# A change to a kernel

A Trainium2 kernel in Tile. Each change is traced through the code before it is run; then its result is given, and at the end why.

## The inputs

From the reference program:

~~~python
D_MODEL = 2048
BATCH = 1
SEQ = 256
DEPTH = 1
CHUNK = 64
Q_BLOCK = 128
D_PLE = 256
EPS = 1e-6
POOL_WIDTH = D_MODEL // 2
POOL_WINDOWS = (2, 4, 8, 16)
POOL_GROUPS = len(POOL_WINDOWS)
POOL_GROUP_WIDTH = POOL_WIDTH // POOL_GROUPS
V_HEAD = 128
MLA_HEADS = (D_MODEL // 2) // V_HEAD
MLA_WIDTH = MLA_HEADS * V_HEAD
QK_NOPE = 128
QK_ROPE = 64
QK_HEAD = QK_NOPE + QK_ROPE
Q_LORA = 512
KV_LORA = 512
ROPE_THETA = 10000.0
MIX_WIDTH = POOL_WIDTH + MLA_WIDTH
IN_COLS = POOL_WIDTH + Q_LORA + KV_LORA + QK_ROPE
PEER_HEADS = 8
PEER_NKEYS = 128
PEER_EXPERTS = PEER_NKEYS * PEER_NKEYS
PEER_DKEY = 256
PEER_HALF = PEER_DKEY // 2
PEER_TOPK = 16
PEER_TOK_BLOCK = 128
kernel_name = "hybrid_pool_mla_peer_ple"
_drawn_inputs = setup_inputs
def setup_inputs(seed: int = 0) -> dict:
    key = jax.random.key(seed)
    ks = jax.random.split(key, 24)
    f32 = jnp.float32
    def nrm(k, shape, scale):
        return jax.random.normal(k, shape, f32) * scale
    def gain(k, n):
        return 1.0 + 0.02 * jax.random.normal(k, (DEPTH, n), f32)
    x = jax.random.normal(ks[0], (BATCH, SEQ, D_MODEL), f32)
    p = jax.random.normal(ks[1], (DEPTH, BATCH, SEQ, D_PLE), f32)
    offs = jax.random.randint(ks[2], (BATCH, 1), 0, 4096, dtype=jnp.int32)
    positions = offs + jnp.arange(SEQ, dtype=jnp.int32)[None, :]
    return {
        "x": x,
        "p": p,
        "positions": positions,
        "mix_norm_gain": gain(ks[3], D_MODEL),
        "w_in": nrm(ks[4], (DEPTH, D_MODEL, IN_COLS), D_MODEL ** -0.5),
        "w_pool": nrm(ks[5], (DEPTH, POOL_GROUPS, POOL_GROUP_WIDTH, POOL_GROUP_WIDTH), POOL_GROUP_WIDTH ** -0.5),
        "pool_scale": 1.0 + 0.1 * jax.random.normal(ks[6], (DEPTH, POOL_WIDTH), f32),
        "q_lat_gain": gain(ks[7], Q_LORA),
        "kv_lat_gain": gain(ks[8], KV_LORA),
        "w_uq": nrm(ks[9], (DEPTH, Q_LORA, MLA_HEADS * QK_HEAD), Q_LORA ** -0.5),
        "w_ukv": nrm(ks[10], (DEPTH, KV_LORA, MLA_HEADS * (QK_NOPE + V_HEAD)), KV_LORA ** -0.5),
        "q_norm_gain": gain(ks[11], QK_HEAD),
        "k_norm_gain": gain(ks[12], QK_HEAD),
        "w_out": nrm(ks[13], (DEPTH, MIX_WIDTH, D_MODEL), MIX_WIDTH ** -0.5),
        "ffn_norm_gain": gain(ks[14], D_MODEL),
        "w_pq": nrm(ks[15], (DEPTH, D_MODEL, PEER_HEADS * PEER_DKEY), D_MODEL ** -0.5),
        "sub_k1": nrm(ks[16], (DEPTH, PEER_HEADS, PEER_NKEYS, PEER_HALF), PEER_HALF ** -0.5),
        "sub_k2": nrm(ks[17], (DEPTH, PEER_HEADS, PEER_NKEYS, PEER_HALF), PEER_HALF ** -0.5),
        "expert_u": nrm(ks[18], (DEPTH, PEER_EXPERTS, D_MODEL), D_MODEL ** -0.5),
        "expert_v": nrm(ks[19], (DEPTH, PEER_EXPERTS, D_MODEL), PEER_HEADS ** -0.5),
        "ple_norm_gain": gain(ks[20], D_MODEL),
        "w_ple_gate": nrm(ks[21], (DEPTH, D_MODEL, D_MODEL), D_MODEL ** -0.5),
        "w_ple_proj": nrm(ks[22], (DEPTH, D_PLE, D_MODEL), D_PLE ** -0.5),
    }
def setup_inputs(seed=0):
    import zlib
    import numpy as np
    out = dict(_drawn_inputs(seed))
    spreads = {}
    factors = {'mix_norm_gain': 3.13,
     'q_lat_gain': 8.0,
     'kv_lat_gain': 6.905,
     'q_norm_gain': 8.0,
     'k_norm_gain': 7.628,
     'ffn_norm_gain': 14.696,
     'ple_norm_gain': 64.0}
    for name, (base, spread) in spreads.items():
        noise = np.random.default_rng([zlib.crc32(name.encode()), seed]).standard_normal(out[name].shape)
        drawn = base * np.exp(spread * noise) if base else spread * noise
        out[name] = __import__('jax').numpy.asarray(drawn.astype(out[name].dtype))
    for name, factor in factors.items():
        out[name] = (out[name] * factor).astype(out[name].dtype)
    return out
~~~

## The kernel

This version passes the check below. Parts that the changes do not touch are left out, as marked.

~~~python
from collections import deque
import numpy as np
import concourse.bass as bass
import concourse.tile as tile
from concourse import mybir
F32 = mybir.dt.float32
F32R = mybir.dt.float32r
BF16 = mybir.dt.bfloat16
I32 = mybir.dt.int32
U32 = mybir.dt.uint32
AF = mybir.ActivationFunctionType
OP = mybir.AluOpType
AX = mybir.AxisListType
PSUM = bass.MemoryType.PSUM
DRAM = bass.MemoryType.DRAM
P = 128
T = 256
D = 2048
KT = D // P
EPS = 1e-6
NH = 8
NE = 128
TOPK = 16
NEG = -3.0e38
MASK = -1.0e30
CAPS = (32, 10, 22, 10, 23)
CLASSES = len(CAPS)
TILE0 = tuple(sum(CAPS[:c]) for c in range(CLASSES))
BLOCKS = ((0, 1), (0,), (0,), (1,), (1,))
SINGLE = (2, 4)
NT = sum(CAPS)
# ... lines 32 to 41 stand in the diff
ROPE_THETA = 10000.0
class Feed:
    def __init__(self, nc, pool, units, loads=2, splits=2, on_pool=()):
        self.nc, self.pool, self.units = nc, pool, units
        self.loads, self.splits, self.on_pool = loads, splits, on_pool
        self.raw = {}
        self.parts = [(u, i) for u, (_, cols, parts, _) in enumerate(units) for i in range(parts)]
        self.ready = deque()
        self.n_load = self.n_split = self.n_got = 0
        self.end = len(units)
        self.scale = {}
    def load(self, upto):
        while self.n_load < min(upto + 1, self.end):
            src, cols, parts, by_part = self.units[self.n_load]
            if callable(src):
                self.raw[self.n_load] = src()
# ... lines 58 to 61 left out
            if by_part:
                for i in range(parts):
                    self.nc.scalar.dma_start(raw[:, i * w:(i + 1) * w], src[:, i * w:(i + 1) * w])
            else:
                self.nc.sync.dma_start(raw[:, :cols], src)
            self.raw[self.n_load] = raw
            self.n_load += 1
    def split(self, upto):
        while self.n_split < min(upto + 1, len(self.parts)):
            u, i = self.parts[self.n_split]
            if u >= self.end:
                break
            self.load(u)
            _, cols, parts, _ = self.units[u]
            w = cols // parts
            r = self.raw[u][:, i * w:(i + 1) * w]
            hi = self.pool.tile([P, 1024], F32R, name="hi", tag="hi")
            lo = self.pool.tile([P, 1024], F32R, name="lo", tag="lo")
            scale = self.scale[u]() if u in self.scale else None
            if scale is None:
                self.nc.scalar.copy(hi[:, :w], r)
                eng = self.nc.gpsimd if self.n_split in self.on_pool else self.nc.vector
                eng.tensor_tensor(lo[:, :w], r, hi[:, :w].bitcast(F32), op=OP.subtract)
            else:
                self.nc.scalar.activation(hi[:, :w], r, AF.Copy, scale=scale)
                self.nc.vector.scalar_tensor_tensor(lo[:, :w], r, scale, hi[:, :w].bitcast(F32),
                                                    op0=OP.mult, op1=OP.subtract)
            self.ready.append((hi[:, :w], lo[:, :w], w))
            self.n_split += 1
    def get(self):
        u, _ = self.parts[self.n_got]
        self.load(u + self.loads)
        self.split(self.n_got + self.splits)
        self.n_got += 1
        return self.ready.popleft()
def emit(tc, a):
# ... lines 98 to 101 left out
    def open_pool(**kw):
        cm = tc.tile_pool(bufs=1, **kw)
        return cm, cm.__enter__()
    def close(*cms):
        for cm in cms:
            cm.__exit__(None, None, None)
    const_cm, const = open_pool(name="const")
    strm_cm = tc.tile_pool(name="stream", bufs=3)
    strm = strm_cm.__enter__()
    ps_cm = tc.tile_pool(name="ps", bufs=8, space=PSUM)
    psp = ps_cm.__enter__()
# ... lines 113 to 117 left out
        return psp.tile([P, 512], F32, name="bank", tag="bank")
    units = []
    def unit(src, cols=2048, parts=2, by_part=False):
        units.append((src, cols, parts, by_part))
# ... lines 122 to 125 left out
            unit(a["w_in_kv"][c, g], 1152)
    for c in range(3):
        unit(a["w_uq"][c])
    for c in range(4):
        unit(a["w_ukv"][c])
    for c in range(2):
        for g in range(4):
            unit(a["w_in_p"][c, g])
    unit(a["w_pool"])
    for half in range(2):
        for n in range(4):
            for g in (2 * half, 2 * half + 1):
                unit(a["w_out"][n, g])
    for j in range(16):
        unit(a["w_pq"][j])
# ... lines 141 to 152 stand in the diff
        if START <= j < START + BETWEEN:
            of_scale[len(units)] = lambda n=j - START: vst["scale"](n)
            unit(lambda t=order[j - START]: vst["load"](*t))
    for n in range(4):
# ... lines 157 to 168 stand in the diff
            unit(a["w_gate"][n, g])
    feed = Feed(nc, strm, units)
    feed.end = held
    feed_v = Feed(nc, strm, [(lambda c=c, i=i: vst["load"](c, i), D, 2, False) for c, i in order[BETWEEN:]], loads=3,
                  on_pool=ON_POOL)
    feed.scale = of_scale
    feed_v.scale = {u: (lambda n=u + BETWEEN: vst["scale"](n)) for u in range(len(feed_v.units))}
    side = deque()
    def hook(n=1):
        for _ in range(n):
            if side:
                side.popleft()()
    def flush():
        while side:
            side.popleft()()
    def mm3(ps, ah, al, bh, bl, start, stop):
        pe.matmul(ps, ah, bh, start=start, stop=False)
        pe.matmul(ps, ah, bl, start=False, stop=False)
        pe.matmul(ps, al, bh, start=False, stop=stop)
    def split_scaled(hi, lo, src, scale):
        act.activation(hi, src, AF.Copy, scale=scale)
        dve.scalar_tensor_tensor(lo, src, scale, f32(hi), op0=OP.mult, op1=OP.subtract)
    def split(hi, lo, src):
        act.copy(hi, src)
        dve.tensor_tensor(lo, src, f32(hi), op=OP.subtract)
    def evac_scaled(dst, ps, scale):
        act.activation(dst, ps, AF.Copy, scale=scale)
    def tok_mm(kts, n, lhs, psl, after=None, t_major=False):
        lh, ll = lhs
        kts = list(kts)
        i = 0
        part = 0
        while i < len(kts):
            wh, wl, w = feed.get()
# ... lines 203 to 205 left out
            order = [(j, t) for j in range(k) for t in range(2)]
            if t_major:
                order = [(j, t) for t in range(2) for j in range(k)]
            for j, t in order:
# ... lines 210 to 214 left out
            (after or hook)(*((part,) if after else ()))
            part += 1
    def feat_mm(bh, bl, ps, after):
        for i in range(2):
            wh, wl, _ = feed.get()
# ... lines 220 to 230 left out
    h = [fr.tile([P, D], F32, name=f"h{t}") for t in range(2)]
    f1_cm, f1 = open_pool(name="front1")
    gx = f1.tile([P, 64 + T], F32, name="gx", tag="qkr", bufs=2)
    sp.dma_start(gx, a["gains_x0"])
    warm = f1.tile([P, 512], F32, name="warm", tag="junk", bufs=2)[:, 0:8]
# ... lines 236 to 241 left out
    def load_x(g):
        xr = f1.tile([P, 4, T], F32, name="xr", tag="xr", bufs=2)
# ... lines 244 to 249 left out
    def split_x(g, xr):
        for i in range(4):
            kt = 4 * g + i
            src = gx[:, 64:] if kt == 0 else xr[:, i, :]
            split_scaled(xH[:, kt, :], xL[:, kt, :], src, g_mix[:, kt:kt + 1])
# ... lines 255 to 264 left out
    def rsqrt_mean(dst, ss, n, tmp_pool):
        w = dst.shape[-1]
        v = tmp_pool.tile([P, 8], F32, name="rs_v", tag="rs_v", bufs=4)
        dve.tensor_scalar(v[:, :w], ss, 1.0 / n, EPS, op0=OP.mult, op1=OP.add)
        pool.tensor_tensor(dst, v[:, :w], nhalf[:, :w], op=OP.pow)
    zp = [f1.tile([P, 1024], F32, name=f"zp{t}", tag="zp", bufs=2) for t in range(2)]
# ... lines 271 to 274 left out
    def junk(n, dt=F32):
        return f1.tile([P, 512], F32, name="junk", tag="junk", bufs=2)[:, :n]
# ... lines 277 to 288 left out
    tok_mm(range(KT), 512, (xH, xL), psl, after=after_q)
# ... lines 290 to 301 left out
    zrow = f1.tile([P, 512], F32, name="zrow", tag="junk", bufs=2)[0:1, :T]
# ... lines 303 to 311 left out
    zl = [f1.tile([P, 1024], F32, name=f"zl{t}", tag="xr", bufs=2) for t in range(2)]
# ... lines 313 to 315 left out
    def x_norm():
        for t in range(2):
            dve.tensor_reduce(ss1[:, t:t + 1], ssx[:, t, :], axis=AX.X, op=OP.add)
        rsqrt_mean(rstd1, ss1, D, f1)
# ... lines 320 to 339 left out
    def tables(t):
# ... lines 341 to 355 left out
        sincos.append(sc)
    side.append(lambda: lat_stats(0))
    for cb in range(4):
        side.append(lambda cb=cb: lat_T(cb))
    side.append(lambda: tables(0))
    side.append(lambda: tables(1))
    for t in range(2):
        for q in (0, 2):
            side.append(lambda t=t, q=q: (x_stats(t, q), x_stats(t, q + 1)))
    side.append(x_norm)
# ... lines 366 to 379 left out
    for cb in range(4, 8):
        side.append(lambda cb=cb: lat_T(cb))
    lat_norm(0)
    side.append(lambda: (lat_stats(1), kr_stats()))
    side.append(lambda: lat_norm(1))
# ... lines 385 to 392 left out
    qrT = f1.tile([P, 4, T], F32, name="qrT", tag="xr", bufs=2)
    krT = f1.tile([P, 4, T], F32, name="krT", tag="xr", bufs=2)
# ... lines 395 to 398 left out
    qkr = [f1.tile([P, 2, NH, 64], F32, name=f"qkr{t}", tag="qkr", bufs=2) for t in range(2)]
    qr = [x[:, 0] for x in qkr]
    kr = [x[:, 1] for x in qkr]
    def rotary(dst, src, t, nh):
# ... lines 403 to 408 left out
        lo, hi = slice(0, 32), slice(32, 64)
        dve.tensor_tensor(t1[:, :, lo], src[:, :, lo], cb, op=OP.mult)
        dve.tensor_tensor(t1[:, :, hi], src[:, :, hi], cb, op=OP.mult)
        dve.tensor_tensor(t2[:, :, lo], src[:, :, hi], sb, op=OP.mult)
        dve.tensor_tensor(t2[:, :, hi], src[:, :, lo], sb, op=OP.mult)
        dve.tensor_tensor(dst[:, :, lo], t1[:, :, lo], t2[:, :, lo], op=OP.subtract)
        dve.tensor_tensor(dst[:, :, hi], t1[:, :, hi], t2[:, :, hi], op=OP.add)
# ... lines 416 to 433 left out
    def k_rot(t):
        kr1 = f1.tile([P, 1, 64], F32, name="krope", tag="krope", bufs=2)
# ... lines 436 to 439 left out
    for t in range(2):
        side.extend([lambda t=t: q_stats(t, 0), lambda t=t: q_stats(t, 1), lambda t=t: q_norm(t),
# ... lines 442 to 448 left out
    def head_T(j, nope, which):
        dst, gcol, src, rsrc, rdst = ((qT, 0, q3s, qr, qrT), (kT, 1, kvs, kr, krT))[which]
        pt = bank()
        if nope:
            for i in range(2):
                for t in range(2):
                    pe.transpose(pt[:, i * T + t * P:i * T + (t + 1) * P], src[t][:, 2 * j + i, 0:128], ident)
# ... lines 456 to 462 left out
    for t in range(2):
        side.extend([lambda t=t: k_stats(t, 0), lambda t=t: k_stats(t, 1), lambda t=t: k_norm(t),
                     lambda t=t: k_rot(t)])
    for j in range(4):
        for which in range(2):
            side.append(lambda j=j, which=which: (head_T(j, True, which), head_T(j, False, which)))
# ... lines 469 to 475 left out
    def softmax(s, out, mx, sm):
        dve.tensor_reduce(mx, s, axis=AX.X, op=OP.max)
# ... lines 478 to 482 left out
    def scores(j):
        sb = []
        for i in range(2):
# ... lines 486 to 496 left out
            sb.append((o0, o1))
        pp = f1.tile([P, 768], F32, name="pp", tag="qkr", bufs=2)
        for i in range(2):
            mx = f1.tile([P, 2], F32, name="mx", tag="mx", bufs=4)
            sm = f1.tile([P, 2], F32, name="sm", tag="sm", bufs=4)
            softmax(sb[i][0], pp[:, 384 * i:384 * i + P], mx[:, 0:1], sm[:, 0:1])
            softmax(sb[i][1], pp[:, 384 * i + P:384 * (i + 1)], mx[:, 1:2], sm[:, 1:2])
        probs[j] = pp
    pTs = {}
    def probs_T(j):
        pp = probs.pop(j)
        for i in range(2):
            pt = bank()
            for b in range(3):
                pe.transpose(pt[:, b * P:(b + 1) * P], pp[:, 384 * i + b * P:384 * i + (b + 1) * P], ident)
# ... lines 512 to 514 left out
    def heads_out(j):
# ... lines 516 to 523 left out
        split(yH[:, 8 + 2 * j:10 + 2 * j, :].rearrange("p a b -> p (a b)"),
# ... lines 525 to 528 left out
    for c in range(8):
# ... lines 530 to 533 left out
        split(dH[:, c, :], dL[:, c, :], pt[:, :T])
# ... lines 535 to 537 left out
    for i in range(2):
        wh, wl, _ = feed.get()
# ... lines 540 to 551 left out
    def w_out_half(half, n, after=None):
# ... lines 553 to 557 left out
    for j in range(4):
        def after_heads(part, j=j):
            if part == 1:
                probs_T(j)
            elif part == 3:
# ... lines 563 to 569 left out
    gt_cm, gt = open_pool(name="gt", side="right")
# ... lines 571 to 577 left out
    over = gt.tile([P, 4], F32, name="over")
# ... lines 579 to 583 left out
    sel_cm, sel = open_pool(name="sel", side="right")
# ... lines 585 to 592 left out
    hd = dramp.tile([2, P, D], F32, name="hd")
# ... lines 594 to 611 left out
    for n in range(4):
        w_out_half(1, n)
        if n < 3:
            side.extend([lambda n=n: h_T(n, 0), lambda n=n: h_T(n, 1), lambda n=n: h_stats(n)])
    flush()
    def h_end(step):
# ... lines 618 to 620 left out
        else:
            h_stats(3)
            for t in range(2):
                dve.tensor_reduce(ss2[:, t:t + 1], ssh[:, t, :], axis=AX.X, op=OP.add)
                sp.dma_start(hd[t], h[t])
            rsqrt_mean(rstd2, ss2, D, f2)
    ones = f2.tile([P, P], F32, name="ones")
    pool.memset(ones, 1.0)
    def make_R():
        pt = bank()
        for t in range(2):
            dg = f2.tile([P, P], F32, name="dg", tag="dg", bufs=2)
# ... lines 633 to 635 left out
    def make_xn(kt):
        dve.tensor_tensor(hg[:, kt, :], hg[:, kt, :], R, op=OP.mult)
        split(xnH[:, kt, :], xnL[:, kt, :], hg[:, kt, :])
# ... lines 639 to 646 left out
    def top16(vals, idx, src, n):
        rest = sel.tile([P, 256], F32, name="rest", tag="rest", bufs=2)
        dve.max(vals[:, 0:8], src)
        dve.match_replace(rest[:, :n], vals[:, 0:8], src, NEG)
        dve.max(vals[:, 8:16], rest[:, :n])
        dve.max_index(idx[:, 0:8], vals[:, 0:8], src)
        dve.max_index(idx[:, 8:16], vals[:, 8:16], rest[:, :n])
    def select_keys(t, hh, half):
        top16(v12[t][:, half, hh, :], i12[t][:, half, hh, :], ssb[t][:, hh, half, :], P)
    def select_pairs(t, hh):
        cand = sel.tile([P, TOPK, TOPK], F32, name="cand", tag="cand", bufs=2)
# ... lines 658 to 666 left out
    def lookup(t, half, h0):
        hs = slice(h0, h0 + 4)
        eq = sel.tile([P, 4 * TOPK, TOPK], F32, name="eq", tag="eq", bufs=1)
# ... lines 670 to 674 left out
        dve.tensor_reduce(e12[t][:, half, hs, :].rearrange("p h k -> p (h k)"), eq, axis=AX.X, op=OP.add)
    gate = {}
    def gates(t):
        g = sel.tile([P, NH, TOPK], F32, name="g", tag="g", bufs=2)
        sm = sel.tile([P, NH], F32, name="gsm", tag="gsm", bufs=2)
        dve.tensor_tensor(g, vs[t], vs[t][:, :, 0:1].to_broadcast([P, NH, TOPK]), op=OP.subtract)
        act.activation(g, g, AF.Exp)
        dve.tensor_reduce(sm, g, axis=AX.X, op=OP.add)
# ... lines 683 to 685 left out
    def slots_T(t):
# ... lines 687 to 692 left out
        rest = sel.tile([P, P], F32, name="grest", tag="grest")
        part = sel.tile([P, P], BF16, name="gpart", tag="gpart")
        dve.tensor_copy(rest, pt[:, 2 * P:3 * P])
        for i in range(3):
            dve.tensor_copy(part, rest)
            if i < 2:
                dve.tensor_copy(gT[:, i, ts, :], part[:, :, None].to_broadcast([P, P, 2]))
                dve.tensor_tensor(rest, rest, part, op=OP.subtract)
# ... lines 701 to 704 left out
    def key_scores(j):
# ... lines 706 to 711 left out
        if j % 4 == 3:
# ... lines 713 to 716 left out
            for hh in (h0, h0 + 1):
                for t in range(2):
                    side.extend([lambda t=t, hh=hh: select_keys(t, hh, 0), lambda t=t, hh=hh: select_keys(t, hh, 1),
                                 lambda t=t, hh=hh: select_pairs(t, hh)])
    for j in range(16):
        ps = bank()
        def after_pq(part, j=j):
            if j == 0:
                h_end(0)
            else:
                key_scores(j - 1)
                hook()
        feat_mm(hgH, hgL, ps, after_pq)
        qp = f2.tile([P, T], F32, name="qp", tag="qp", bufs=2)
# ... lines 731 to 734 left out
        elif j == 1:
# ... lines 736 to 740 left out
    st = {"tiles": 0, "groups": 0, "wk": None, "CB": None, "n_used": 0, "n_list": 0, "oh": deque(),
          "pace": 0.0, "vp": None, "asked": 0, "due": deque()}
    cms = {}
    onehots = {}
    def open_wk():
        close(sel_cm)
        cms["wk"], st["wk"] = open_pool(name="wk", side="right")
        cms["B"], pB = open_pool(name="actB", side="right")
# ... lines 749 to 751 left out
    def group_hots(g):
        wk = st["wk"]
        onehots[g] = []
        sh = [P, 2, 64, 2]
        for u in range(2):
            tk = 4 * g + 2 * u
            oo = wk.tile([P, 4, 2, P], BF16, name="oo", tag="oo", bufs=3)
            m1 = wk.tile([P, 2, P], BF16, name="m1", tag="m1")
# ... lines 760 to 765 left out
            for i in range(2):
                evac_scaled(oo[:, 2, i], m1[:, i], gT2[:, tk + i:tk + i + 1])
                onehots[g].append((oo[:, 3, i], [oo[:, k, i] for k in range(3)]))
    def group(g):
# ... lines 770 to 776 left out
            m = min(max(st["tiles"] - base, 0), 64)
# ... lines 778 to 781 left out
        st["groups"] += 1
    def u_done(j, ps):
        C = CA if j < 64 else st["CB"]
        dst = C[:, j % 64, :]
        c = 4 * st["groups"]
        if c < T:
            act.activation(dst[:, c:], ps[:, c:T], AF.Gelu_apprx_tanh)
        if c > 0:
            tmp = st["wk"].tile([P, T], F32, name="gl", tag="gl")
            act.activation(tmp[:, :c], ps[:, :c], AF.Gelu_apprx_tanh)
            dve.tensor_tensor(dst[:, :c], tmp[:, :c], dst[:, :c], op=OP.mult)
        st["tiles"] += 1
    coef_rows = (coefD[1:1 + P * N0, :].rearrange("(p i) t -> p i t", i=N0),
                 coefD[1 + P * N0:, :].rearrange("(p i) t -> p i t", i=NE - N0))
    spans = deque([(8 * i, 8 * i + 8) for i in range(15)] + [(120, 124), (124, 126), (126, 127), (127, 128)])
    def write_coefs(eng):
        lo, hi = spans.popleft()
        C, b = (CA, 0) if lo < 64 else (st["CB"], 64)
        rows, r = (coef_rows[0], 0) if lo < N0 else (coef_rows[1], N0)
        eng.dma_start(rows[:, lo - r:hi - r, :], C[:, lo - b:hi - b, :])
    def kept(n, name):
        return st["wk"].tile([P, n], F32, name=name, tag="oo", bufs=3)
    def ring(shape, dt, name):
        return st["vp"].tile(shape, dt, name=name, tag="lt", bufs=3)
    def used(lo, hi, b):
        if "used" not in st:
            ut = kept(512, "used")
            st["used"] = ut[:, 0:2 * P].rearrange("p (b i) -> p b i", b=2)
            st["k1"] = ut[:, 2 * P:3 * P].bitcast(BF16).rearrange("p (k c) -> p k c", c=2)
            pool.iota(st["k1"], pattern=[[1, P], [0, 2]], base=1, channel_multiplier=0,
                      allow_small_or_imprecise_dtypes=True)
        C, o = (CA, 0) if lo < 64 else (st["CB"], 64)
        nz = gT.rearrange("p a t c -> p (a t c)")[:, :(hi - lo) * P].rearrange("p (i t) -> p i t", t=P)
        tc.keep_in_program_order(dve.tensor_single_scalar(
            nz, C[:, lo - o:hi - o, b * P:(b + 1) * P], 0.0, op=OP.not_equal))
        tc.keep_in_program_order(dve.tensor_reduce(st["used"][:, b, lo:hi], nz, axis=AX.X, op=OP.add))
        st["n_used"] = hi
    def open_vp():
# ... lines 820 to 826 stand in the diff
        st["cb"] = ct[:, 0:CLASSES * P].rearrange("p (c i) -> p c i", c=CLASSES)
        st["tot"] = e1T.rearrange("p (c i) k -> p c (i k)", c=4)
        st["tot4"] = e2T.rearrange("p (c i) k -> p c (i k)", c=4)[:, 0]
        st["ones"], st["tri"] = ct[:, 6 * P:6 * P + 1], ct[:, 7 * P:8 * P]
        pool.memset(st["cb"], 0.0)
        pool.memset(st["ones"], 1.0)
        pool.memset(st["tri"], 1.0)
        pool.affine_select(out=st["tri"], in_=st["tri"], compare_op=OP.is_gt, fill=0.0, base=0,
                           pattern=[[1, P]], channel_multiplier=-1)
        lt = kept(512, "lf")
        st["lf"] = lt[:, 0:2 * NL].rearrange("p (a n) -> p a n", a=2)
        st["lohi"] = lt[:, 2 * NL:2 * NL + 2 * P].bitcast(BF16).rearrange("p (a i c) -> p a i c", a=2, c=2)
    def classes(s):
        lo, hi = STAGES[s:s + 2]
        w = hi - lo
        m = st["used"][:, :, lo:hi]
        cf = ring([P, 2, P], F32, "cf")
        one = gT2.rearrange("p (b i) -> p b i", b=2)[:, :, :w]
        st["cf"] = [cf[:, 0, :w], m[:, 0], one[:, 0], m[:, 1], one[:, 1]]
        st["pos"] = cf[:, 1, :w]
        dve.tensor_scalar(one, m, 1.0, None, op0=OP.is_equal)
        dve.tensor_scalar(m, m, 0.0, None, op0=OP.is_gt)
        dve.tensor_tensor(cf[:, 0, :w], m[:, 0], m[:, 1], op=OP.mult)
        dve.tensor_tensor(m, m, cf[:, 0:1, :w].to_broadcast([P, 2, w]), op=OP.subtract)
        dve.tensor_tensor(one, one, m, op=OP.mult)
        dve.tensor_tensor(m, m, one, op=OP.subtract)
        dve.tensor_copy(st["cb"][:, 0, lo:hi], cf[:, 0, :w])
        for b in range(2):
            dve.tensor_copy(st["cb"][:, 1 + 2 * b, lo:hi], m[:, b])
            dve.tensor_copy(st["cb"][:, 2 + 2 * b, lo:hi], one[:, b])
    def total(c):
        return st["tot"][:, c] if c < 4 else st["tot4"]
    def totals(s):
        tt = bank()
        for c in range(CLASSES):
            pe.matmul(tt[:, c:c + 1], st["cb"][:, c], st["ones"], start=True, stop=True)
        act.copy(st["tot"], tt[:, 0:4, None].to_broadcast([P, 4, P]))
        act.copy(st["tot4"], tt[:, 4:5].to_broadcast([P, P]))
    def ranks(s):
        lo, hi = STAGES[s:s + 2]
        st["rank"] = bank()
        w = hi - lo
        for c in range(CLASSES):
            r = st["rank"][:, c * w:(c + 1) * w]
            pe.matmul(r, st["tri"], st["cb"][:, c, lo:hi], start=True, stop=False)
            pe.matmul(r, total(c), st["tri"][:, lo:hi], start=False, stop=True)
    def places(s):
        lo, hi = STAGES[s:s + 2]
        w = hi - lo
        pos = st["pos"]
        okt = ring([P, 2, P], F32, "ok")
        ok, tmp = okt[:, 0, :w], okt[:, 1, :w]
        for c in range(CLASSES):
# ... lines 880 to 886 stand in the diff
            if c:
                dve.tensor_tensor(pos, pos, tmp, op=OP.add)
        dve.tensor_scalar(pos, pos, -1.0, None, op0=OP.add)
    def places2(s):
        lo, hi = STAGES[s:s + 2]
        w = hi - lo
        lt = ring([P, 2, P], I32, "lhi")
        lhi = lt[:, :, :w]
        dve.tensor_copy(lhi[:, 1], st["pos"])
        dve.tensor_single_scalar(lhi[:, 0], lhi[:, 1], P - 1, op=OP.bitwise_and)
        dve.tensor_single_scalar(lhi[:, 1], lhi[:, 1], 7, op=OP.arith_shift_right)
        dve.tensor_copy(st["lohi"][:, :, :w], lhi[:, :, :, None].to_broadcast([P, 2, w, 2]))
        st["list"] = bank()
    def places3(s):
        cf = st["cf"]
        for c in (0, 2, 3, 4):
# ... lines 903 to 910 stand in the diff
            sh = [P, 4, n // 2, 2]
# ... lines 912 to 918 stand in the diff
        dve.tensor_tensor(pairs(oh[:, 0]), pairs(oh[:, 0]),
# ... lines 920 to 928 stand in the diff
            st["n_list"] += 1
    def list_end(s):
        into_list(s)
        out = st["list"][:, :2 * NL].rearrange("p (a n) -> p a n", a=2)
        if s == 0:
            dve.tensor_copy(st["lf"], out)
        else:
            dve.tensor_tensor(st["lf"], out, st["lf"], op=OP.add)
    def indices(i):
        v1, i2 = st["lf"][:, 0, :NT], st["lf"][:, 1, :NT]
        rows = ring([P, 2, NT], F32, "rows")
        rv, rc = rows[:, 0], rows[:, 1]
        late = ring([P, NT], F32, "late")
        dve.scalar_tensor_tensor(rv, v1, float(P), i2, op0=OP.mult, op1=OP.add)
        dve.tensor_scalar(rv, rv, -float(P), 0.0, op0=OP.add, op1=OP.max)
        dve.tensor_scalar(late, i2, float(NE - 2 * N0), float((P - 1) * N0), op0=OP.mult, op1=OP.add)
        dve.scalar_tensor_tensor(late, v1, N0 + 0.5, late, op0=OP.is_gt, op1=OP.mult)
        dve.scalar_tensor_tensor(rc, i2, float(N0), v1, op0=OP.mult, op1=OP.add)
        dve.tensor_tensor(rc, rc, late, op=OP.add)
        for b, seg in enumerate((rc[:, TILE0[1]:TILE0[3]], rc[:, TILE0[3]:NT])):
            dve.tensor_scalar(seg, seg, 2.0, float(b), op0=OP.mult, op1=OP.add)
        dve.tensor_copy(vst["idx"][i], rows)
    def set_flag():
        dve.tensor_reduce(over[:, 3:4], over[:, 0:3], axis=AX.X, op=OP.max)
        pt = bank()
        pe.matmul(pt[0:1, 0:1], over[:, 3:4], over[:, 3:4], start=True, stop=True)
# ... lines 955 to 968 stand in the diff
        else:
            raw = strm.tile([P, D], F32, name="raw", tag="raw")
        vst["n"] += 1
        pool.indirect_dma_start(out=raw, out_offset=None, in_=a["V"],
                                in_offset=bass.IndirectOffsetOnAxis(ap=row(c, i, 0), axis=0))
        return raw
    vst["load"] = load_v
    half_rows = coefD.rearrange("r (b t) -> (r b) t", b=2)
    def coef_load(c, i):
# ... lines 978 to 985 stand in the diff
    def coef_split(cr):
        n = vst["ready"]
        vst["ready"] += 1
        ch = st["vp"].tile([P, T], F32R, name="ccH", tag="ccH", bufs=3)
        if order[n][0] in SINGLE:
            scales[n] = st["vp"].tile([P, 1], F32, name="cs", tag="cs", bufs=4)
            dve.tensor_reduce(scales[n], cr, axis=AX.X, op=OP.add)
            dve.tensor_single_scalar(ch[:, :P], cr, 0.0, op=OP.not_equal)
            return ch, None
        w = cr.shape[-1]
        cl = st["vp"].tile([P, T], F32R, name="ccL", tag="ccL", bufs=3)
        split(ch[:, :w], cl[:, :w], cr)
        return ch, cl
    def scale_of(n):
        while vst["ready"] <= n:
            while not crs:
                hook()
            ccs.append(coef_split(crs.popleft()))
        return scales.get(n)
    vst["scale"] = scale_of
    crs, ccs, acc = deque(), deque(), [None, None]
    turns = [[j for j, (c, _) in enumerate(order) if t in BLOCKS[c]] for t in range(2)]
    def first_coefs():
        while spans[0][0] < STAGES[1]:
            write_coefs(sp)
        crs.extend(coef_load(*order[n]) for n in range(3))
    def last_tile(after):
        ch, cl = ccs.popleft()
        parts = [feed_v.get() for _ in range(2)]
# ... lines 1015 to 1021 left out
    def v_tile(n, f, after=lambda i: None):
        c = order[n][0]
        if n + 3 < NT:
            crs.append(coef_load(*order[n + 3]))
        scale_of(min(n + 1, NT - 1))
        ch, cl = ccs.popleft()
        for i in range(2):
            vh, vl, _ = f.get()
            for t in BLOCKS[c]:
                if acc[t] is None:
                    acc[t] = [bank() for _ in range(4)]
                ts = slice(t * P, (t + 1) * P) if c == 0 else slice(0, P)
                for q in range(2):
                    ns = slice(512 * q, 512 * (q + 1))
                    out, begin, end = acc[t][2 * i + q], n == turns[t][0], n == turns[t][-1]
                    if cl is None:
                        pe.matmul(out, ch[:, ts], vh[:, ns], start=begin, stop=False)
                        pe.matmul(out, ch[:, ts], vl[:, ns], start=False, stop=end)
                    else:
                        mm3(out, ch[:, ts], cl[:, ts], vh[:, ns], vl[:, ns], start=begin, stop=end)
# ... lines 1042 to 1048 stand in the diff
    for j in range(NE):
        ps = bank()
        if j == 0:
            def after_u0(part):
                key_scores(15)
            feat_mm(xnH, xnL, ps, after_u0)
            close(f2_cm, f_cm)
            cms["A"], pA = open_pool(name="actA")
            CA = pA.tile([P, 64, T], F32, name="CA")
            for t in range(2):
                side.append(lambda t=t: decode(t))
                for half in range(2):
                    for h0 in (0, 4):
                        side.append(lambda t=t, half=half, h0=h0: lookup(t, half, h0))
                side.append(lambda t=t: gates(t))
                side.append(lambda t=t: slots_T(t))
            side.append(open_wk)
            side.append(lambda: group_hots(0))
            for g in range(64):
                side.append(lambda g=g: group(g))
                if g + 1 < 64:
                    side.append(lambda g=g: group_hots(g + 1))
# ... lines 1071 to 1073 left out
        if st["groups"] == 64:
            while st["asked"] < 120 and st["asked"] + 8 <= j + 1:
                for b in range(2):
                    side.append(lambda lo=st["asked"], b=b: used(lo, lo + 8, b))
                st["asked"] += 8
                if st["asked"] in STAGES:
                    st["due"].append(STAGES.index(st["asked"]) - 1)
            if j % 2 == 0 and spans[0][1] + 2 <= st["tiles"]:
                write_coefs(sp)
            if st["vp"] is None and spans[0][0] >= 64 and st["n_used"] >= 64:
                open_vp()
            if st["vp"] is not None and st["due"]:
                s = st["due"].popleft()
                side.extend(stage_tasks(s))
                if s == 0:
                    side.extend([lambda: indices(0), first_coefs])
        if j == NE - 2:
            side.extendleft(lambda b=b: used(120, 127, b) for b in range(2))
        u_hook()
        if START <= j < START + BETWEEN:
            v_tile(j - START, feed, lambda i: u_hook() if i else None)
    flush()
    feed.load(held - 1)
# ... lines 1097 to 1103 stand in the diff
    def proj(n, between=lambda: None):
        psl = [bank(), bank()]
        wh, wl, _ = feed.get()
        for kt in range(2):
            for t in range(2):
                ts, ns = slice(t * P, (t + 1) * P), slice(512 * kt, 512 * (kt + 1))
                mm3(psl[t], pH[:, kt, ts], pL[:, kt, ts], wh[:, ns], wl[:, ns], start=kt == 0, stop=kt == 1)
            if kt == 0:
                between()
        for t in range(2):
            yield lambda t=t: act.copy(pp[t][:, 512 * n:512 * (n + 1)], psl[t])
# ... lines 1115 to 1140 stand in the diff
        h2 = [pl.tile([P, D], F32, name=f"h2{t}") for t in range(2)]
        for t in range(2):
# ... lines 1143 to 1159 stand in the diff
            feed.load(held + 1)
    def tail(acc, pl, h2, last, filler):
        sse = pl.tile([P, 2, 4], F32, name="sse")
        ss3 = pl.tile([P, 2], F32, name="ss3")
        rstd3 = pl.tile([P, 2], F32, name="rstd3")
        gH = s2.tile([P, KT, T], F32R, name="gH", tag="yH")
        gL = s2.tile([P, KT, T], F32R, name="gL", tag="yL")
        def add_values(n, ts=range(2)):
            for t in ts:
                hs = h2[t][:, 512 * n:512 * (n + 1)]
                dve.tensor_tensor(hs, acc[t][n], hs, op=OP.add)
        def h2_stats(n):
            for t in range(2):
                jk = pl.tile([P, 512], F32, name="junk3", tag="junk3", bufs=2)
                act.activation(jk, h2[t][:, 512 * n:512 * (n + 1)], AF.Square, accum_out=sse[:, t, n:n + 1])
# ... lines 1175 to 1185 left out
        def rstd():
            for t in range(2):
                dve.tensor_reduce(ss3[:, t:t + 1], sse[:, t, :], axis=AX.X, op=OP.add)
            rsqrt_mean(rstd3, ss3, D, pl)
# ... lines 1190 to 1192 left out
        in_order = tc.manual_schedule(engines={mybir.EngineType.PE, mybir.EngineType.DVE, mybir.EngineType.Activation})
        in_order.__enter__()
# ... lines 1195 to 1197 left out
        for n in range(4):
# ... lines 1199 to 1201 left out
            if n == 0:
                in_order.__exit__(None, None, None)
            for t in range(2):
                for q in range(2 if n == 3 else 1):
                    w = 256 if n == 3 else 512
                    o = pl.tile([P, 512], F32, name="o", tag="o", bufs=4)[:, :w]
                    cs = slice(512 * n + w * q, 512 * n + w * (q + 1))
                    act.activation(o, psl[t][:, w * q:w * (q + 1)], AF.Sigmoid, scale=rstd3[:, t:t + 1])
                    dve.tensor_tensor(o, o, pp[t][:, cs], op=OP.mult)
                    dve.tensor_tensor(o, o, h2[t][:, cs], op=OP.add)
                    (sp if n == 3 and t == 1 and q == 1 else act).dma_start(a["out"][t * P:(t + 1) * P, cs], o)
    def last_adds(add_values):
        def after(t):
            if t == 0:
                feed.split(feed.n_got)
            for n in range(2):
                add_values(n, [t])
            if t == 1:
                feed.split(feed.n_got + 1)
        last_tile(after)
    tail(acc, pl, h2, last_adds, lambda: proj_all(3))
    close(e_cm)
    def all_values():
        fb_cm, fb = open_pool(name="fb", side="right")
# ... lines 1226 to 1234 left out
        for rows, i0 in ((coef_rows[0], 0), (coef_rows[1], N0)):
            with tc.For_i(0, rows.shape[1], 1) as j:
                raw = fb.tile([P, D], F32, name="fraw")
# ... lines 1238 to 1240 left out
                vh = fb.tile([P, D], F32R, name="fvh")
                vl = fb.tile([P, D], F32R, name="fvl")
                split(vh, vl, raw)
                ch = fb.tile([P, T], F32R, name="fch")
                cl = fb.tile([P, T], F32R, name="fcl")
                split(ch, cl, cr)
# ... lines 1247 to 1256 left out
    with tc.If(n_over > 0):
# ... lines 1258 to 1260 left out
        for n in range(4):
            for g in range(4):
                again.append((a["w_gate"][n, g], 2048, 2, False))
# ... lines 1264 to 1270 left out
    close(cms["V"], cms["wk"], gt_cm, s2_cm, dram_cm, ps_cm, strm_cm, const_cm)
# ... lines 1272 to 1278 left out
    return np.ascontiguousarray(m.reshape(4, 2, P, T).transpose(2, 1, 0, 3), dtype=np.float32)
def _layout(inp):
# ... lines 1281 to 1288 left out
    d = {
# ... lines 1290 to 1293 left out
        "gains_x0": c(np.concatenate([
            col(i["mix_norm_gain"][0], 16), col(i["ffn_norm_gain"][0], 16), col(i["ple_norm_gain"][0], 16),
            col(i["q_lat_gain"][0], 4), col(i["kv_lat_gain"][0], 4), col(i["pool_scale"][0], 8), x.T[0:P]], axis=1)),
        "rope_gain": c(np.broadcast_to(np.stack([i["q_norm_gain"][0, 128:], i["k_norm_gain"][0, 128:]])[None],
                                       (P, 2, 64))),
        "nope_gain": c(np.stack([i["q_norm_gain"][0, :128], i["k_norm_gain"][0, :128]], axis=1)),
# ... lines 1300 to 1318 left out
def kernel(**inputs):
# ... lines 1320 to 1326 left out
    aps["out"] = nc.dram_tensor("out_h", (T, D), F32, kind="ExternalOutput").ap()
    with tile.TileContext(nc, schedule_with_timeline_sim=True) as tc:
        with tc.manual_schedule(engines={mybir.EngineType.SP}):
            emit(tc, aps)
    r = _run(nc, [{f"in_{k}": v for k, v in arrays.items()}], core_ids=[0])
    return r.results[0]["out_h"].reshape(1, T, D)
~~~

## The check

Each version is built for the chip and then run in the instruction-level simulator with its race detector on. The run must end, and the outputs must be finite and agree with the reference within bounds. A version can fail by a data race, a semaphore race, a deadlock, NaN or inf, wrong values, a read of memory that it has not written, or a refusal by the build. The simulator fills memory that was never written with NaN and refuses most reads of bytes that still belong to an earlier tile. Tile gives a tile its slot at its first write; tiles of one tag take their slots in the order in which the code first writes them, while other ready work may be reordered; a deadlock over slots is found when the kernel is built.

## Change 1, to the kernel above

~~~diff
--- before.py
+++ after.py
@@ -32,10 +32,10 @@
 ROWS = NE * P
 STAGES = (0, 96, 120, 128)
 N0 = STAGES[1]
-EARLY = {1: 6, 2: 15}
+EARLY = (0, 6, 15, 0, 0)
 BETWEEN = 11
 START = 116
-FREE = 17
+H2 = 21
 ON_POOL = (1, 2)
 NL = NT + NT % 2
 WINDOWS = (2, 4, 8, 16)
@@ -141,12 +141,6 @@
     vst = {"n": 0, "ready": 0}
     scales = {}
     order = [(2, i) for i in range(BETWEEN)]
-    rest = {1: 0, 2: BETWEEN}
-    while any(rest[c] < EARLY[c] for c in rest):
-        for c in rest:
-            if rest[c] < EARLY[c]:
-                order.append((c, rest[c]))
-                rest[c] += 1
     of_scale = {}
     for j in range(NE):
         unit(a["U"][j])
@@ -157,12 +151,12 @@
         if n == 3:
             held = len(units)
         unit(a["w_proj"][n], 1024, 1)
-    todo = [[EARLY.get(c, 0), CAPS[c] - (c == 0)] for c in range(CLASSES)]
-    total = [n - k for k, n in todo]
-    while any(k < n for k, n in todo):
-        c = max(range(CLASSES), key=lambda c: (todo[c][1] - todo[c][0]) / total[c])
-        order.append((c, todo[c][0]))
-        todo[c][0] += 1
+    for lows, highs in (((0, 0, BETWEEN, 0, 0), EARLY), (EARLY, (CAPS[0] - 1,) + CAPS[1:])):
+        todo = [[lo, hi] for lo, hi in zip(lows, highs)]
+        while any(k < n for k, n in todo):
+            c = max(range(CLASSES), key=lambda c: (todo[c][1] - todo[c][0]) / max(highs[c] - lows[c], 1))
+            order.append((c, todo[c][0]))
+            todo[c][0] += 1
     order.append((0, CAPS[0] - 1))
     for n in range(4):
         for g in range(4):
@@ -820,7 +814,8 @@
         close(cms["A"])
         cms["V"], vp = open_pool(name="vp")
         st["vp"] = vp
-        st["pr"] = vp.tile([P, 2 * T], F32, name="pr")
+        st["pp"] = [vp.tile([P, D], F32, name=f"pp{t}") for t in range(2)]
+        st["pr"] = st["pp"][1][:, :2 * T]
         sp.dma_start(st["pr"], a["pT"])
         vst["idx"] = [vp.tile([P, 2, NT], I32, name=f"idx{i}") for i in range(2)]
         ct = kept(512, "ct").bitcast(BF16)
@@ -880,7 +875,7 @@
             r = st["rank"][:, c * w:(c + 1) * w]
             cf = st["cf"][c]
             dve.scalar_tensor_tensor(ok, r, CAPS[c] * P - 0.5, cf, op0=OP.is_lt, op1=OP.mult)
-            if c in EARLY and s > 0:
+            if s > 0:
                 dve.scalar_tensor_tensor(ok, r, EARLY[c] * P - 0.5, ok, op0=OP.is_gt, op1=OP.mult)
             dve.tensor_tensor(cf, cf, ok, op=OP.subtract)
             dve.scalar_tensor_tensor(tmp if c else pos, r, TILE0[c] * P + 1.0, ok, op0=OP.add, op1=OP.mult)
@@ -903,8 +898,7 @@
             dve.tensor_tensor(cf[1], cf[1], cf[c], op=OP.add)
         dve.tensor_reduce(over[:, s:s + 1], cf[1], axis=AX.X, op=OP.max)
     def columns(s, k):
-        if s < 2:
-            into_list(s)
+        into_list(s, 1)
         j = k - STAGES[s]
         lohi = st["lohi"]
         def among(a, n):
@@ -912,7 +906,7 @@
             return (iotab[:, :n].rearrange("p (i c) -> p i c", c=2)[:, None].to_broadcast(sh),
                     a[:, :, None, :].to_broadcast(sh))
         ol = ring([P, 4, P], BF16, "ol")
-        oh = st["vp"].tile([P, 2, 4, NL], BF16, name="oh", tag="oh", bufs=2)
+        oh = st["vp"].tile([P, 2, 4, NL], BF16, name="oh", tag="oh", bufs=3)
         dve.tensor_tensor(pairs(ol), *among(lohi[:, 0, j:j + 4], P), op=OP.is_equal)
         dve.tensor_tensor(pairs(oh[:, 0]), *among(lohi[:, 1, j:j + 4], NL), op=OP.is_equal)
         dve.tensor_scalar(oh[:, 1], oh[:, 0], i2col, None, op0=OP.mult)
@@ -920,9 +914,9 @@
                           st["k1"][:, k:k + 4, None, :].to_broadcast([P, 4, NL // 2, 2]), op=OP.mult)
         for i in range(4):
             st["oh"].append((ol[:, i], oh[:, :, i]))
-    def into_list(s):
+    def into_list(s, keep=0):
         out = st["list"][:, :2 * NL].rearrange("p (a n) -> p a n", a=2)
-        while st["oh"]:
+        while len(st["oh"]) > 4 * keep:
             ol, oh = st["oh"].popleft()
             k = st["n_list"]
             pe.matmul(out, ol, oh, start=(k == STAGES[s]), stop=(k == STAGES[s + 1] - 1))
@@ -955,14 +949,14 @@
         dve.tensor_copy(flag, pt[0:1, 0:1])
     def stage_tasks(s):
         lo, hi = STAGES[s:s + 2]
-        out = [lambda f=f: f(s) for f in (classes, totals, ranks, places, places2, places3)]
+        out = [lambda f=f: f and f(s) for f in (classes, None, totals, None, ranks, None, places, places2, places3)]
         for k in range(lo, hi, 4):
             out.append(lambda k=k: columns(s, k))
-        out.append(lambda: list_end(s))
+        out += [lambda: None, lambda: list_end(s)]
         return out
     def row(c, i, which):
         n = TILE0[c] + i
-        return vst["idx"][0 if i < EARLY.get(c, 0) else 1][:, which, n:n + 1]
+        return vst["idx"][0 if i < EARLY[c] else 1][:, which, n:n + 1]
     def load_v(c, i):
         if vst["n"] < BETWEEN + 3 or vst["n"] % 2:
             raw = st["vp"].tile([P, D], F32, name="vraw", tag="vraw", bufs=3)
@@ -978,8 +972,8 @@
         w = T if c == 0 else P
         cr = st["vp"].tile([P, T], F32, name="cr", tag="cr", bufs=4)
         src = coefD if c == 0 else half_rows
-        if i < EARLY.get(c, 0):
-            src = src[0:2 * (1 + P * N0), :]
+        if i < EARLY[c]:
+            src = src[0:(1 if c == 0 else 2) * (1 + P * N0), :]
         pool.indirect_dma_start(out=cr[:, :w], out_offset=None, in_=src,
                                 in_offset=bass.IndirectOffsetOnAxis(ap=row(c, i, 1), axis=0))
         return cr[:, :w]
@@ -1042,7 +1036,7 @@
             after(i)
     CA = None
     def u_hook(*_):
-        st["pace"] += 1.75 if st["wk"] and st["groups"] < 64 else 1.0
+        st["pace"] += 1.75 if st["wk"] and st["groups"] < 64 else 1.25
         while st["pace"] >= 1.0:
             hook()
             st["pace"] -= 1.0
@@ -1097,7 +1091,7 @@
     while spans:
         write_coefs(sp)
     vp = st["vp"]
-    pp = [vp.tile([P, D], F32, name=f"pp{t}") for t in range(2)]
+    pp = st["pp"]
     pH = vp.tile([P, 2, T], F32R, name="pH")
     pL = vp.tile([P, 2, T], F32R, name="pL")
     split(pH.rearrange("p a b -> p (a b)"), pL.rearrange("p a b -> p (a b)"), st["pr"])
@@ -1115,26 +1109,14 @@
     def proj_all(n):
         for f in proj(n):
             f()
-    s = len(STAGES) - 2
     feed_v.load(2)
-    in_order = tc.manual_schedule(engines={mybir.EngineType.PE, mybir.EngineType.DVE, mybir.EngineType.Activation})
-    in_order.__enter__()
-    proj_all(0)
     for b in range(2):
         used(127, 128, b)
-    classes(s)
-    out = list(proj(1, lambda: totals(s)))
-    feed_v.split(0)
-    for f in out:
-        f()
-    out = list(proj(2, lambda: ranks(s)))
-    places(s)
-    places2(s)
-    feed_v.split(1)
-    columns(s, 120)
-    columns(s, 124)
-    for f in out:
-        f()
+    for n in range(3):
+        proj_all(n)
+        feed_v.split(n)
+    side.extend(stage_tasks(2))
+    side.append(lambda: indices(1))
     close(cms["B"])
     e_cm, pl = open_pool(name="ple", side="right")
     def load_h2(pl):
@@ -1143,17 +1125,10 @@
             sp.dma_start(h2[t], hd[t])
         return h2
     for j in range(BETWEEN, NT - 1):
-        v_tile(j, feed_v)
-        if j == BETWEEN:
-            list_end(s)
-            indices(1)
-        elif j == FREE + 8:
-            places3(s)
-        elif j == NT // 2:
+        v_tile(j, feed_v, lambda i: hook())
+        if j == NT // 2:
             set_flag()
-        if j == FREE:
-            in_order.__exit__(None, None, None)
-        if j == FREE + 4:
+        if j == H2:
             h2 = load_h2(pl)
         elif j == NT - 6:
             feed.end = len(units)
~~~

### Trace

1. Hunks in order.
- Constants: `EARLY` becomes `(0, 6, 15, 0, 0)`; `FREE` goes; `H2 = 21`.
- The early part of `order` moves into a two-phase loop.
- `open_vp`: `pp` is allocated here; `pr` becomes a view `pp[1][:, :512]`.
- `places`: the `is_gt` mask at `s > 0` now covers all classes.
- `columns`/`into_list`: `keep=1`; tag `oh` goes from bufs 2 to 3; tag `lt` (bufs 3) carries `ol`.
- `stage_tasks`: empty tasks added.
- `row`, `coef_load`: tuple lookups.
- `u_hook`: pace 1.25.
- Tail: `manual_schedule` removed; `used(127,128)` moved up; stage 2 and `indices(1)` go to `side`, hooked inside `v_tile`; `load_h2` stays at 21 (17+4).

2. `order`. Phase 1, lows (0,0,11,0,0), highs (0,6,15,0,0): 6+4 = 10 tiles, positions 11..20. Empty classes score 0, so they are never picked while work remains. Phase 2: 31+4+7+10+23 = 75, positions 21..95, then (0,31) at 96. Total 97 = NT. At the start all ratios are 1, so position 21 is (0,0), which reads `idx[1]` and the whole `coefD`. The early set is the same as before.

3. `places` mask. For c in 0, 3, 4 and s > 0 the test is `r > -0.5`. The rank is a sum of counts, at least 0, so `ok` is unchanged. In `coef_load`, `i < EARLY[0] = 0` never holds, and classes 1 and 2 get factor 2 as before.

4. Is `indices(1)` traced before the first use of `idx[1]`? After `flush()` the queue holds `stage_tasks(2)`: 9 head entries, `columns` at 120 and 124, one empty task, `list_end`: 13 entries, and `indices(1)` is the 14th. `v_tile` calls `after(i)` twice per tile, so tiles 11..17 give 14 hooks, and `indices(1)` runs at the end of tile 17.
- `coef_load(*order[n+3])` reaches position 21 at n = 18, after hook 14.
- `feed_v` unit u is `order[11+u]`; tile j gets unit j−11 and loads up to u+3. Unit 10 (position 21) is loaded at u = 7, j = 18. `split(n_got+2)` at j = 17 reaches part 15, unit 7 only.
- `scale_of` hooks only when `crs` is empty, which can only bring tasks earlier.
The margin is zero but sufficient: the write is traced before the first read.

5. `feed_v.split(n)` for n = 0, 1, 2 splits three parts where two were split before. Tags `hi`/`lo` have 3 slots. At n = 2 `proj(2)` has consumed its own part, and its lookahead is stopped by `u >= self.end` (`held` is `w_proj[3]`). At n = 0: `feed` holds `w_proj[1]`, `w_proj[2]` ready (2 slots); `w_proj[0]`'s slot frees after its matmuls, so part 0 takes it. Parts 1 and 2 take the slots of `w_proj[1]` and `w_proj[2]` after their matmuls, traced earlier. At tile 11 the first get runs `split(0+2)`, already done. The second get splits part 3 into part 0's slot, whose matmuls were traced before. No cycle. Units 0 and 1 are (1,0) and (2,11); `scale_of(12)` pops `crs`, which holds 11..13 after tile 10.

6. `pr` aliases `pp[1]`. The DMA writes columns 0..511; `split(pH, pL, st["pr"])` reads them; `proj_all(0)` then overwrites `pp[1][:, 0:512]` by `act.copy`. One tile, so the write-after-read is tracked, and the copy also depends on matmuls that read `pH` and `pL`. The remaining columns are written before the tail reads them. `pp[0]` gets its slot at first write.

7. Space in `vp`. `pr` (2048 B) goes, one `oh` slot comes: 2·4·98·2 = 1568 B. `pp` was already in `vp`. Net smaller.

8. Tag `lt` with `keep=1`, stage 2. Order of tiles: `cf`, `ok`, `lhi`, `ol`(120), `ol`(124), `rows`, `late`.
- `ol`(120) is fourth and needs a slot that one of the first three frees. `cf`'s later readers are `places`, `places2` (`pos`) and `places3`, all traced earlier now, since `places3` precedes `columns`.
- `columns(124)`: `into_list(2,1)` sees 4 entries, not more than 4, so no matmul. After it 8 are queued; `list_end` drains all with `start` at k = 120 and `stop` at 127.
- In a long stage, the third `columns` call sees 8, drains 4, then allocates: at most 2 live `ol` plus nothing else, within 3; `oh` likewise. If `coef_load` or `indices(0)` ring tiles interleave, they are released at once.
`n_list` runs on consecutively, and every stage ends in `list_end`.

9. PSUM, tag `bank`, 8 slots. During the `v_tile` loop `acc[0]` holds 4 banks. Positions 11..20 are classes 1 and 2, block 0 only, so `acc[1]` opens at position 21 (class 0) and takes 4 more. Stage 2's `tt`, `rank` and `list` banks are used in tiles 12..17 (`list_end` is hook 13) and their readers are traced before tile 21. They free in time.
`set_flag` at j = 48 calls `bank()` while both `acc` sets are open: 8 banks live. This call site is unchanged, `j == NT // 2` before and after. `pt = bank()` in `set_flag` is context, and line 113–117 of `bank` are left out, so how the ninth bank is found is not shown. The change does not alter either the position or the live set at 48.

10. `over[:, 2]` is written by `places3(2)` at hook 9, before `set_flag` at 48; `over[:, 3]` follows it.

11. `close(cms["B"])` now comes before `classes(2)`. Stage 2 reads `used`, `gT2`, `e1T`, `e2T`, `cb`, none from `CB` by the printed lines; `used(127,128,b)` and `write_coefs` read `CB` before the close. `gT2`, `e1T`, `e2T` were allocated in lines left out; `places3(2)` formerly read `one` (a `gT2` view) after the close, and `into_list` ran after it too. `slots_T` writes `e1T`/`e2T` before `open_wk`, so they predate `actB`. `k1`, `iotab`: `k1` is in `wk`.

12. Stage 1 in the U loop. Stage 0 now has 9+24+2+2 = 37 tasks and stage 1 has 9+6+2 = 17, against pace 1.25 rather than 1.0. `v_tile(0)` at j = 116 needs `first_coefs` traced: `scale_of` hooks until `crs` is filled, but `load_v` of its tile comes first and reads `idx[0]`. Stage 0 becomes due at j = 95; up to 116 there are about 21 iterations with one u_hook from `feat_mm` (call left out) plus one: about 21·2·1.25 ≈ 52 hooks, against 37 tasks plus `used` tasks (2 per 8 iterations). Before: 42 against 33. The margin grew. With one hook per iteration neither version would fit.

13. Removed `manual_schedule`. It fixed only ordering; data waits come from tile tracking. Free reordering keeps first writes per tag in program order, and steps 5, 8, 9 show every slot's release traced before its reuse. `used` writes `nz` into `gT`, kept in program order.

14. Weighing. No fault was followed to a failure. The riskiest new access is the gather through `idx[1]` at tile 18, closed by `side.append(lambda: indices(1))` falling on hook 14 of `v_tile(j, feed_v, lambda i: hook())`. Remaining risk is a slot deadlock from the freer schedule. The version is expected to pass.

Verdict before the run: it passes the check (chance of passing: 77 in 100).

### Result

The version passed the check.

## Why change 1 passed

A near version deadlocked:

~~~text
DeadlockException: Deadlock detected!
Tile bank_14957 (needed by I-14958, InstMatmult from kernel.py::857) is waiting for a slot of tag 'bank' (without tag= or offset=, a tile's tag is its name) of pool 'ps' (bufs=8); all of that tag's slots are held by bank_13800, bank_13801, bank_13802, bank_13803, bank_14897, bank_14898, bank_14899, bank_14900.
If the tiles on a line above must be live at the same time, raise bufs= for their tag or give some of them another tag.
  line 1301, in kernel: with tile.TileContext(nc, schedule_with_timeline_sim=True) as tc:
~~~

From that version to this one:

~~~diff
--- before.py
+++ after.py
@@ -31,7 +31,7 @@
 NT = sum(CAPS)
 ROWS = NE * P
-STAGES = (0, 88, 128)
+STAGES = (0, 96, 120, 128)
 N0 = STAGES[1]
-EARLY = (19, 5, 13, 5, 13)
+EARLY = (0, 6, 15, 0, 0)
 BETWEEN = 11
 START = 116
@@ -944,5 +944,5 @@
         dve.tensor_copy(vst["idx"][i], rows)
     def set_flag():
-        dve.tensor_reduce(over[:, 3:4], over[:, 0:2], axis=AX.X, op=OP.max)
+        dve.tensor_reduce(over[:, 3:4], over[:, 0:3], axis=AX.X, op=OP.max)
         pt = bank()
         pe.matmul(pt[0:1, 0:1], over[:, 3:4], over[:, 3:4], start=True, stop=True)
@@ -1037,5 +1037,5 @@
     CA = None
     def u_hook(*_):
-        st["pace"] += 1.75 if st["wk"] and st["groups"] < 64 else 1.0
+        st["pace"] += 1.75 if st["wk"] and st["groups"] < 64 else 1.25
         while st["pace"] >= 1.0:
             hook()
@@ -1116,6 +1116,6 @@
         proj_all(n)
         feed_v.split(n)
-    side.extend(stage_tasks(1))
-    side.extend([lambda: indices(1), set_flag])
+    side.extend(stage_tasks(2))
+    side.append(lambda: indices(1))
     close(cms["B"])
     e_cm, pl = open_pool(name="ple", side="right")
@@ -1127,4 +1127,6 @@
     for j in range(BETWEEN, NT - 1):
         v_tile(j, feed_v, lambda i: hook())
+        if j == NT // 2:
+            set_flag()
         if j == H2:
             h2 = load_h2(pl)
~~~

The tightest place is tag `bank`, 8 slots. The change moves stage 2 into `v_tile(j, feed_v, lambda i: hook())`, so `totals`, `ranks` and `places2` each ask for a bank while `acc` is open. By the code, `acc[t]` takes 4 banks at the first tile of block t and holds them until the tail.

`EARLY = (0, 6, 15, 0, 0)` keeps this right. Positions 11..20 are classes 1 and 2, block 0 only, so 4 banks stay free. `list_end` is hook 13, in tile 17, and `acc[1]` opens at tile 21.

The near version has `EARLY = (19, 5, 13, 5, 13)`. All ratios start at 1, so position 11 is (0,0) and `acc[1]` opens at once. The message lists two runs of four holders, bank_13800 to bank_13803 and bank_14897 to bank_14900, which matches the code, where `acc[0]` and `acc[1]` hold all 8 slots from tile 11 on. The waiting matmul I-14958 stands at line 857, which by the line numbers of the diffs is the matmul of `totals`, third task of `stage_tasks(1)`. The late tiles need `idx[1]`, which depends on that matmul, and the banks free only after those tiles.

The rule comes from the message and the code: a ninth tile waits for a release, and deadlocks when the release depends on it. `set_flag` also asks for a ninth bank, but no `v_tile` reads its result, so it likely just waits for `add_values`. The near version built no program.

On a chip. No chip run of this version is shown, and a pass in the simulator leaves that open.

The trace in hindsight. The forecast was right. Step 9 decided it, with step 2's order: stage 2's banks finish by tile 17, and `acc[1]` opens at 21. Step 14 ranked `idx[1]` as riskiest; the near run failed on banks.

Step 5 is false at "holds 11..13 after tile 10": `scale_of(11)` has already popped 11, so `crs` holds 12 and 13.

Step 8 is false where it gives `coef_load` ring tiles: its tile has tag `cr`, not `lt`.

Step 13 is false at "every slot's release traced before its reuse": the bank of `set_flag` at j = 48 is freed only by the tail's `add_values`, traced later.

Step 9 left that ninth bank to left-out lines; steps 11 and 12 also rested on left-out lines. The pass settles the ninth bank and the freer schedule: the build found no slot deadlock.

To carry over. When tasks that take a PSUM tile move inside a loop whose accumulators hold slots of the same tag, count the held slots at each request. Where none is free, check whether the holders' release depends on the waiting task.
